# A change to a kernel

A Trainium2 kernel in raw Bass. Each change is traced through the code before it is run; then its result is given, and at the end why.

## The inputs

From the reference program:

~~~python
D_MODEL = 2048
BATCH = 1
SEQ = 256
DEPTH = 1
DEC_BATCH = 8
DEC_SEQ = 4
PAST_LEN = 2048
PAGE_SIZE = 128
RET_HEADS = 4
RET_DK = 256
RET_DV = 512
RET_CHUNK = 128
ROPE_BASE = 10000.0
RET_QK = RET_HEADS * RET_DK
RET_V = RET_HEADS * RET_DV
RWKV_HEADS = 16
RWKV_N = 64
RWKV_W = RWKV_HEADS * RWKV_N
DECAY_LORA = 64
AAA_LORA = 64
GATE_LORA = 160
SHIFT_W = 3 * RWKV_W + DECAY_LORA + AAA_LORA + GATE_LORA
D_FF = 5632
NORM_EPS = 1e-6
GN_EPS_RET = 1e-6
GN_EPS_RWKV = 64e-5
PROJ_W = 2 * RET_QK + 2 * RET_V + SHIFT_W + 2 * D_MODEL
Z_SPLITS = (RET_QK, 2 * RET_QK, 2 * RET_QK + RET_V, 2 * RET_QK + 2 * RET_V,
            2 * RET_QK + 2 * RET_V + SHIFT_W, 2 * RET_QK + 2 * RET_V + SHIFT_W + D_MODEL)
S_SPLITS = (RWKV_W, 2 * RWKV_W, 3 * RWKV_W, 3 * RWKV_W + DECAY_LORA, 3 * RWKV_W + DECAY_LORA + AAA_LORA)
kernel_name = "retention_rwkv7_gated_macaron_step"
_drawn_inputs = setup_inputs
def setup_inputs(seed: int = 0) -> dict:
    key = jax.random.key(seed)
    ks = jax.random.split(key, 32)
    f32 = jnp.float32
    L = DEPTH
    D = D_MODEL
    def nrm(k, shape, s):
        return jax.random.normal(k, shape, f32) * s
    return {
        "x_prompt": nrm(ks[0], (BATCH, SEQ, D), 1.0),
        "x_sample": nrm(ks[1], (DEC_BATCH, DEC_SEQ, D), 1.0),
        "state_ret": nrm(ks[2], (L, DEC_BATCH, RET_HEADS, RET_DK, RET_DV), 0.3),
        "state_rwkv": nrm(ks[3], (L, DEC_BATCH, RWKV_HEADS, RWKV_N, RWKV_N), 0.3),
        "state_shift": nrm(ks[4], (L, DEC_BATCH, SHIFT_W), 1.0),
        "norm_ffn1": 1.0 + nrm(ks[5], (L, D), 0.05),
        "ffn1_w_gu": nrm(ks[6], (L, D, 2 * D_FF), D ** -0.5),
        "ffn1_w_down": nrm(ks[7], (L, D_FF, D), D_FF ** -0.5),
        "norm_mix": 1.0 + nrm(ks[8], (L, D), 0.05),
        "w_in": nrm(ks[9], (L, D, PROJ_W), D ** -0.5),
        "w_ret_o": nrm(ks[10], (L, RET_V, D), RET_V ** -0.5),
        "rwkv_mu": jax.random.uniform(ks[11], (L, SHIFT_W), f32),
        "rwkv_w0": jax.random.uniform(ks[12], (L, RWKV_W), f32, -4.0, 0.0),
        "rwkv_w_up": nrm(ks[13], (L, DECAY_LORA, RWKV_W), 0.5 * DECAY_LORA ** -0.5),
        "rwkv_a0": nrm(ks[14], (L, RWKV_W), 0.5),
        "rwkv_a_up": nrm(ks[15], (L, AAA_LORA, RWKV_W), AAA_LORA ** -0.5),
        "rwkv_g_up": nrm(ks[16], (L, GATE_LORA, RWKV_W), GATE_LORA ** -0.5),
        "rwkv_k_k": 0.85 + nrm(ks[17], (L, RWKV_W), 0.05),
        "rwkv_k_a": 1.0 + nrm(ks[18], (L, RWKV_W), 0.05),
        "rwkv_r_k": nrm(ks[19], (L, RWKV_HEADS, RWKV_N), 0.1),
        "rwkv_ln_w": 1.0 + nrm(ks[20], (L, RWKV_W), 0.05),
        "rwkv_ln_b": nrm(ks[21], (L, RWKV_W), 0.01),
        "w_rwkv_o": nrm(ks[22], (L, RWKV_W, D), RWKV_W ** -0.5),
        "w_out": nrm(ks[23], (L, D, D), D ** -0.5),
        "norm_ffn2": 1.0 + nrm(ks[24], (L, D), 0.05),
        "ffn2_w_gu": nrm(ks[25], (L, D, 2 * D_FF), D ** -0.5),
        "ffn2_w_down": nrm(ks[26], (L, D_FF, D), D_FF ** -0.5),
        "norm_final": 1.0 + nrm(ks[27], (D,), 0.05),
    }
def setup_inputs(seed=0):
    import zlib
    import numpy as np
    out = dict(_drawn_inputs(seed))
    spreads = {}
    factors = {'rwkv_ln_w': 4.606, 'rwkv_ln_b': 25.687, 'norm_ffn2': 3.068}
    for name, (base, spread) in spreads.items():
        noise = np.random.default_rng([zlib.crc32(name.encode()), seed]).standard_normal(out[name].shape)
        drawn = base * np.exp(spread * noise) if base else spread * noise
        out[name] = __import__('jax').numpy.asarray(drawn.astype(out[name].dtype))
    for name, factor in factors.items():
        out[name] = (out[name] * factor).astype(out[name].dtype)
    return out
~~~

## The kernel

This version passes the check below. Parts that the changes do not touch are left out, as marked.

~~~python
from contextlib import ExitStack
import numpy as np
import concourse.bass as bass
from concourse import mybir
F32, F32R = mybir.dt.float32, mybir.dt.float32r
ALU, ACT = mybir.AluOpType, mybir.ActivationFunctionType
P = 128
D = 2048
KT = D // P
FF = 5632
HALF = FF // 2
HT = HALF // P
SEQ, SB, ST = 256, 8, 4
NS = SB * ST
T = SEQ + NS
RH, DK, DV = 4, 256, 512
VT = DV // P
RW = 1024
PAIRS = RW // P
# ... lines 20 to 26 left out
PP = 3 * P + 8
C_W0, C_A0, C_KK, C_KA, C_RK, C_LNW, C_LNB, C_OKA = (3 * P + n for n in range(8))
# ... lines 29 to 31 left out
C_KD = C_QD + SB * NS
C_FOLD = C_KD + 4
LEVELS = (2, 4, 8, 16, 32)
# ... lines 35 to 37 left out
IDLE = 10
MIX_BLOCKS, MIX_PAIRS = 18, 10
GATE_PAIRS = 2 * D // (2 * P)
# ... lines 41 to 54 stand in the diff
    "gh", "upd0", "u_s", "u1", "upd1", "u2", "upd2", "u_s_turned", "u3", "upd3", "upd_s", "out", "out_s", "mean", "var")
RW_ACT = tuple(f"{n}0" for n in EACH_ACT) + ("eye",) + tuple(f"{n}1" for n in EACH_ACT) + ("nv_out",) + tuple(f"y_out{s}" for s in LEVELS) + (
    "h_out", "us_out", "y_out", "y_high", "y_square", "y_root")
RW_DVE = tuple(f"{n}{q}" for q in range(2) for n in EACH_DVE) + ("x1", "xt1") + tuple(
# ... lines 59 to 67 stand in the diff
def each(q):
    return tuple((f"rw_{n}{q}", w) for n, w in EACH_GAPS) + (("rw_" + RW_GAPS[q][0], RW_GAPS[q][1]),)
GAPS = tuple(("ret_" + n, w) for n, w in RET_GAPS) + each(0) + each(1) + tuple(("rw_" + n, w) for n, w in RW_GAPS[2:])
# ... lines 71 to 77 left out
def last_block(j):
    return 2 * j + 1 if j < 8 else 8 + j
def build(nc, d):
    with ExitStack() as ctx:
# ... lines 82 to 90 left out
        psum = ctx.enter_context(nc.psum_tensor("psum", [P, 8, 512], F32))
# ... lines 92 to 110 left out
        scale = sb("scale", [P, T])
# ... lines 112 to 121 left out
        zs = sb("zs", [P, 3, 2, 1 + SEQ + SB * (ST + 1)])
# ... lines 123 to 168 left out
        ksq_hi = sb("ksq_hi", [P, T], F32R, at=place[0])
        bc = sb("bc", [P, T])
        ksq_lo = sb("ksq_lo", [P, T], F32R, at=place[0])
        kc = sb("kc", [P, T])
        ksq = kc
# ... lines 174 to 198 left out
        scores = sb("scores", [P, 384 + NS])
# ... lines 200 to 222 left out
        pp2 = sb("pp", [P, 2, PP])
        s0_2 = sb("s0", [P, 2, SB, N])
        rkv2 = sb("rkv", [P, 2, 3, T])
        rkv = rkv2[:, 0]
# ... lines 227 to 245 left out
        used = sem("used")
        psum_free = [sem("psum_free0"), sem("psum_free1")]
        loaded, mix_loaded = sem("loaded"), sem("mix_loaded")
        spilled, x_back = sem("spilled"), sem("x_back")
# ... lines 250 to 269 left out
        ret_pe, ret_act, ret_dve = sem("ret_pe"), sem("ret_act"), sem("ret_dve")
        rw_pe, rw_act, rw_dve, rw_pool = sem("rw_pe"), sem("rw_act"), sem("rw_dve"), sem("rw_pool")
# ... lines 272 to 274 left out
        zs_used = sem("zs_used")
# ... lines 276 to 286 left out
        def at(steps, name, unit):
            return unit * len(steps) + (steps.index(name) + 1)
# ... lines 289 to 301 left out
            def do(self, ins, wait=True):
                ins.then_inc(self.s, 1)
                self.n += 1
                if wait:
                    self.eng.wait_ge(self.s, self.base + self.n)
# ... lines 307 to 323 left out
        for n in range(2):
            if n:
                lora_ph = phase(2, 2, 1)
                mix_ph = phase(MIX_BLOCKS, MIX_PAIRS, RH)
                gates_ph = phase(GATE_BLOCKS, GATE_PAIRS, 1)
                ret_o_ph = phase(4, 2, PAIRS // 2)
                rw_o_ph = phase(2, 2, PAIRS // 2)
                w_out_ph = phase(4, 2, 4)
# ... lines 332 to 338 left out
        def units_free_of_rwkv(eng, i):
            eng.wait_ge(rw_dve, i * len(RW_DVE) + len(RW_DVE))
# ... lines 341 to 357 left out
        def mixed_in(eng, i, pairs=MIX_PAIRS):
            for s in range(2):
                eng.wait_ge(psum_free[s], i * 5 + (mix_ph[1] // 2 + (pairs + 1 - s) // 2))
        block = ctx.enter_context(nc.Block())
        @block.sync
        def _(sp):
# ... lines 364 to 390 left out
            def store_gate(j):
                sp.wait_ge(gate_z_made, j + 1)
                sp.dma_start(d["gates"][j // PAIRS, j % PAIRS // 2, j % 2], gate_z[:, j % 2, :, :]).then_inc(gate_z_sent[j % 2], 16)
# ... lines 394 to 403 left out
            def load_gate(i, j, n):
                wait(sp, gate_used, i * 2 + (n * PAIRS + j - 1))
                sp.dma_start(gate_m[:, j, :, :], d["gates"][n, i, j]).then_inc(gate_back[j], 16)
# ... lines 407 to 425 left out
        def _(pe):
# ... lines 427 to 430 left out
            def pair(i, ph, j, g, nblk, nk, hi, lo, widths=(P, P), ready=None, halves=False, between=None, unit=8):
# ... lines 432 to 435 left out
                for jj in range(j, j + nblk):
# ... lines 437 to 453 left out
                    mm.then_inc(used, 1)
# ... lines 455 to 512 left out
            def piece(i, ph, n, q, hi=h_hi, lo=h_lo):
# ... lines 514 to 526 left out
                if q == PARTS - 1:
                    mm.then_inc(used, 1)
            def transpose(out, in_, n=P):
                return pe.transpose(out, in_, ident[0:n, 0:n])
            def retention(h, weave):
                def step(mm):
                    mm.then_inc(ret_pe, 1)
                def after(s, steps, name):
                    pe.wait_ge(s, at(steps, name, h))
# ... lines 536 to 539 left out
                wait(pe, rw_act, h * len(RW_ACT))
# ... lines 541 to 585 left out
                after(ret_act, RET_ACT, "o_s0")
                for m in range(VT):
                    out = psum[:, 4 + m // 2, (m % 2) * SEQ:(m % 2 + 1) * SEQ]
                    pe.matmul(out, v_tok[:, 0, m * P:(m + 1) * P], scores[:, 0:SEQ], start=(m % 2 == 0), stop=False,
                              skip_group_check=True)
                    mm = pe.matmul(out[:, P:SEQ], v_tok[:, 1, m * P:(m + 1) * P], scores[:, SEQ:384], start=False,
# ... lines 592 to 600 left out
                after(ret_act, RET_ACT, "state0")
                pe.sem_inc(parted, 1)
                pe.matmul(psum[0:NS, 6, :], scores[0:NS, 384:384 + NS], v_tok_s[:, :], start=True, stop=False,
                          skip_group_check=True)
                cross(1, 6)
                after(ret_act, RET_ACT, "state1")
# ... lines 607 to 611 left out
                after(ret_act, RET_ACT, "o_s1")
# ... lines 613 to 627 left out
            def rwkv(i, weave):
                def step(mm):
                    mm.then_inc(rw_pe, 1)
                def after(s, steps, name):
                    pe.wait_ge(s, at(steps, name, i))
                def mixed(q):
                    if q:
                        after(rw_dve, RW_DVE, "masked_s0")
                    after(rw_dve, RW_DVE, f"up_low{q}")
                    triple = ((up_hi, lora_hi), (up_hi, lora_lo), (up_lo, lora_hi))
                    for n, (up, low) in enumerate(triple):
                        for v, bank in ((halves[0], 4), (halves[1], 5)):
                            pe.matmul(psum[:, bank, 0:T], up[v, 0, :], low[v, 0, :], start=(n == 0), stop=(n == 2))
                    for n, (up, low) in enumerate(triple):
                        pe.matmul(psum[:, 6, 0:T], up[:, 1, :], low[:, 1, :], start=(n == 0), stop=False)
                    step(pe.matmul(psum[:, 6, 0:T], up_hi[0:3 * GATE1, 2, :], lora_3[:, :], start=False, stop=True))
                    weave(f"rw_lora{q}")
                    after(rw_dve, RW_DVE, f"square_low{q}")
                    pe.matmul(psum[:, 7, 0:T], head_w[:, :], ksq_hi[:, :], start=True, stop=False)
                    step(pe.matmul(psum[:, 7, 0:T], head_w[:, :], ksq_lo[:, :], start=False, stop=True))
                    weave(f"rw_kk_sum{q}")
                    weave(f"rw_kk_root{q}")
                    after(rw_dve, RW_DVE, f"rk_low{q}")
# ... lines 651 to 654 left out
                    src = [ar[:, q, 0], bc[:, :], kc[:, :], rkv2[:, q, 2]]
                    for n in (3, 2, 0, 1):
                        if n == 0:
                            after(rw_dve, RW_DVE, f"abk{q}")
# ... lines 659 to 667 left out
                    after(rw_act, RW_ACT, f"turned_s{q}")
                    after(rw_dve, RW_DVE, f"bonus{q}")
# ... lines 670 to 684 left out
                    after(rw_act, RW_ACT, f"turned_out{q}")
# ... lines 686 to 715 left out
                after(rw_act, RW_ACT, "eye")
                before = "x1", "xt1"
                for s in LEVELS:
                    after(rw_pool, RW_POOL, f"lm{s}")
                    after(rw_dve, RW_DVE, before[0])
                    if s == 2:
                        after(rw_act, RW_ACT, "nv_out")
# ... lines 723 to 894 left out
        def _(act):
            ch = Chain(act, act_chain)
            def split(n, first, cols=BLK):
                slot = first % 2
                act.wait_ge(raw_landed[slot], n * 8 + 16 * (first // 2 + 1))
                wait(act, used, n + (first - 1))
                act.activation(w_hi[:, slot, 0:cols], raw[:, slot, 0:cols], ACT.Copy).then_inc(hi_made, 2)
            def split_parts(n, first):
                slot = first % 2
                act.wait_ge(raw_landed[slot], n * 8 + 16 * (first // 2 + 1))
                wait(act, used, n + (first - 1))
# ... lines 906 to 910 left out
            def root(r):
                act.wait_ge(mean_made, r + 1)
                act.activation(scale[:, :], psum[:, 4, 0:T], ACT.Sqrt, bias=eps_c[:, 0:1]).then_inc(root_made, 1)
            def gain(r, k):
                hi = (h_hi, xg_hi, h_hi, x)[r]
                act.activation(hi[:, k, :], x[:, k, :], ACT.Copy, scale=gains[:, r, k:k + 1]).then_inc(gained, 1)
# ... lines 917 to 927 left out
            def first_square(pairs):
                for k in pairs:
                    act.activation(first_sq[:, 2 * k:2 * k + 2, :], x[:, 2 * k:2 * k + 2, :], ACT.Square).then_inc(first_squares, 1)
# ... lines 931 to 940 left out
            def feed(n):
                for f in range(2):
                    (b, g), (bd, _) = ffn[n][f]
                    done = (2 * n + f) * (HT // 2)
                    gates = done
# ... lines 946 to 948 left out
                    def up(i):
# ... lines 950 to 959 left out
                        if is_first(i) and f == 0:
                            if n == 0:
                                root_begins()
                            root(2 * n)
                            split(4, b)
                        act.wait_ge(gate_scaled, i + (gates + 1))
# ... lines 966 to 992 left out
            root(1)
            for k in range(KT):
                act.wait_ge(normed, k + 1)
# ... lines 996 to 1002 stand in the diff
                ch.do(act.activation(dst[0:w, 0:tiles, 1:1 + SEQ], psum[0:w, s:s + tiles, 0:SEQ], ACT.Copy), wait=False)
                sample = dst[0:w, 0:tiles, 1 + SEQ:].rearrange("p a (b t) -> p a b t", t=ST + 1)
                for a in range(tiles):
                    ins = act.activation(sample[:, a, :, 1:], psum[0:w, s + a, SEQ:T].rearrange("p (b t) -> p b t", t=ST),
                                         ACT.Copy)
                    if a < tiles - 1:
                        ch.do(ins, wait=False)
                ins.then_inc(psum_free[g % 2], 1)
            act.wait_ge(lora_shifted, 1)
            ch.do(act.activation(rkv[0:64, 0, :], rkv[0:64, 0, :], ACT.Tanh), wait=False)
            ch.do(act.activation(rkv[:, 1, :], rkv[:, 1, :], ACT.Sigmoid), wait=False)
            ch.do(act.activation(rkv[0:3 * GATE1, 2, :], rkv[0:3 * GATE1, 2, :], ACT.Sigmoid))
            ch.do(act.activation(lora_hi[:, :, :], rkv[:, 0:2, :], ACT.Copy), wait=False)
            act.activation(lora_3[:, :], rkv[0:3 * GATE1, 2, :], ACT.Copy).then_inc(lora_high, 1)
            act.wait_ge(mix_loaded, 16 * MIX_LOADS)
            act.activation(head_w[:, :], head_raw[:, :], ACT.Copy).then_inc(head_made, 1)
            def read_out(i, ph, j):
                if j in (3, 4) or ph is mix_ph and j < 3:
                    return
                b, g = ph
                act.wait_ge(used, i * MIX_BLOCKS + (b + last_block(j) + 1))
# ... lines 1024 to 1026 left out
                if j < 3:
                    return z_copy(zs[:, j], 2, g + j)
                elif j < 7:
                    ins = act.activation(vg[:, 0, 2 * (j - 5):2 * (j - 5) + 2, :], psum[:, s:s + 2, 0:T], ACT.Copy)
                elif j == 7:
# ... lines 1032 to 1035 left out
            def piece(i, ph, n, q):
                if q == 0:
                    split_parts(i * MIX_BLOCKS, ph[0] + n + 1)
                if q == PARTS - 1:
                    for j in range(MIX_PAIRS - 1):
                        if last_block(j) == n:
                            read_out(i, ph, j)
            def gates_piece(n, q):
# ... lines 1044 to 1046 left out
                if q == PARTS - 1 and n % 2 == 1:
                    j = n // 2
                    if j < 2:
                        act.wait_ge(zs_used, RH)
                    act.wait_ge(used, b + n + 1)
# ... lines 1052 to 1056 left out
            def retention(h, weave):
                def step(ins):
                    ins.then_inc(ret_act, 1)
                def after(s, steps, name):
                    act.wait_ge(s, at(steps, name, h))
                after(ret_pe, RET_PE, "turned")
                step(act.activation(v_tok[:, :, :], psum[:, 6:8, :], ACT.Copy))
                act.wait_ge(rc_landed, h * 16 + 16)
                for tt in range(2):
                    ins = act.activation(k_tok[:, tt, :], psum[:, 4, tt * 256:(tt + 1) * 256], ACT.Copy,
                                         scale=rc[:, C_KD + tt:C_KD + tt + 1])
                    step(ins) if tt else ch.do(ins, wait=False)
                ch.do(act.activation(v_3[:, :], psum[0:3 * NS, 5, :], ACT.Copy), wait=False)
                step(act.activation(v_tok_s[:, :], psum[0:NS, 5, :], ACT.Copy))
                read_out(h, mix_ph, MIX_PAIRS - 1)
                weave("ret_turned")
                after(ret_pe, RET_PE, "scores")
                ch.do(act.activation(k_s[:, :], psum[0:3 * NS, 4, 0:256], ACT.Copy, scale=rc[0:3 * NS, C_KD + 2:C_KD + 3]))
# ... lines 1075 to 1097 left out
                    send(bb)
                after(ret_dve, RET_DVE, "o_sample_back")
                after(ret_act, RET_ACT, "o_prompt_out")
# ... lines 1101 to 1111 stand in the diff
            def rwkv(i, weave, final=False):
                def step(ins):
                    ins.then_inc(rw_act, 1)
                def after(s, steps, name):
                    act.wait_ge(s, at(steps, name, i))
# ... lines 1117 to 1128 stand in the diff
                    ch.do(act.activation(decays[:, 0, :], csum[:, 0, :], ACT.Exp, scale=-KAPPA), wait=False)
                    ch.do(act.activation(decays[:, 1, :], csum[:, 0, :], ACT.Exp, scale=KAPPA), wait=False)
                    step(act.activation(decays[:, 2, :], csum[:, 1, :], ACT.Exp, scale=-KAPPA))
                    weave(f"rw_kk_sum{q}")
                    after(rw_dve, RW_DVE, f"kk_max{q}")
                    step(act.activation(kn[:, :], kn[:, :], ACT.Sqrt))
                    after(rw_dve, RW_DVE, f"rk{q}")
# ... lines 1136 to 1141 left out
                    after(rw_pe, RW_PE, f"turned{q}")
# ... lines 1143 to 1146 left out
                    if not q:
                        ch.do(act.activation(xm[:, :, :], eye[:, :].unsqueeze(1).broadcast_to([P, NB, CH]), ACT.Copy), wait=False)
                        step(act.activation(xt[:, 1:NB, :], eye[:, :].unsqueeze(1).broadcast_to([P, NB - 1, CH]), ACT.Copy))
                    if not q:
                        act.wait_ge(pp_landed[1], i * 32 + 32)
                        after(rw_dve, RW_DVE, "masked0")
                        step(act.activation(up_hi[:, :, :], pp2[:, 1, 0:3 * P].rearrange("p (a m) -> p a m", m=P), ACT.Copy))
# ... lines 1154 to 1157 left out
                ch.do(act.activation(nv[:, 1:NB, :].rearrange("p a b -> p (a b)"), psum[:, 4, :], ACT.Copy), wait=False)
# ... lines 1159 to 1172 left out
                ch.do(act.activation(hs[:, :, 1, :], ar[:, :, 1, SEQ:T], ACT.Copy), wait=False)
                after(rw_pe, RW_PE, "gh")
                ch.do(act.activation(hs[:, :, 0, :], psum[:, 6:8, 256:256 + NS], ACT.Copy), wait=False)
# ... lines 1176 to 1178 left out
                for q in range(2):
                    ins = act.activation(us[:, q, :, :].rearrange("p a (b t) -> p b a t", t=ST),
                                         psum[:, 7, 320 + 64 * q:384 + 64 * q].rearrange("p (b a t) -> p b a t", a=2, t=ST), ACT.Copy)
                    step(ins) if q else ch.do(ins, wait=False)
# ... lines 1183 to 1185 left out
                for h in range(2):
                    dst = ysb[:, :, 0:SEQ].rearrange("p q (a h t) -> p h q a t", a=2, h=2)[:, h]
                    ins = act.activation(dst, psum[:, 6 + h, 0:256].rearrange("p (q a t) -> p q a t", q=2, a=2), ACT.Copy)
                    step(ins) if h else ch.do(ins, wait=False)
                after(rw_dve, RW_DVE, "y")
                step(act.activation(y_hi[:, :, :], ysb[:, :, :], ACT.Copy))
                weave("rw_out")
                after(rw_dve, RW_DVE, "centred")
                ch.do(act.activation(ysq[:, :, :], yc[:, :, :], ACT.Square))
# ... lines 1195 to 1202 left out
            for n in range(5, MIX_BLOCKS):
                for q in range(PARTS):
                    piece(0, mix_ph, n, q)
            def with_projections(i):
                def mine(n, q):
                    if (n, q) == (last_block(0), PARTS - 1):
                        act.wait_ge(zs_used, i + 1)
# ... lines 1210 to 1249 left out
        def _(dve):
            ch = Chain(dve, dve_chain)
            do = ch.do
            def split_half(n, first, half):
                slot, c = first % 2, slice(half * BLK // 2, (half + 1) * BLK // 2)
                dve.wait_ge(hi_made, n * 2 + (2 * first + half + 1))
                dve.tensor_tensor(w_lo[:, slot, c], raw[:, slot, c], w_hi[:, slot, c].bitcast(F32), ALU.subtract).then_inc(lo_made, 1)
            def split(n, first, cols=BLK):
                slot = first % 2
                dve.wait_ge(hi_made, n * 2 + 2 * (first + 1))
                dve.tensor_tensor(w_lo[:, slot, 0:cols], raw[:, slot, 0:cols], w_hi[:, slot, 0:cols].bitcast(F32),
                                  ALU.subtract).then_inc(lo_made, 2)
# ... lines 1262 to 1264 left out
            def gain_low(r, k):
                hi, lo = ((h_hi, h_lo), (xg_hi, xg_lo), (h_hi, h_lo))[r]
                dve.wait_ge(gained, r * KT + k + 1)
                dve.scalar_tensor_tensor(out=lo[:, k, :], in0=x[:, k, :], scalar=gains[:, r, k:k + 1],
                                         in1=hi[:, k, :].bitcast(F32), op0=ALU.mult, op1=ALU.subtract).then_inc(gained_lo, 1)
# ... lines 1270 to 1288 left out
            def feed(n):
                for f in range(2):
                    (b, g), (bd, gd) = ffn[n][f]
                    done = (2 * n + f) * (HT // 2)
                    gates = done
                    def product(i):
                        dve.wait_ge(used, i * 4 + (b + 4))
                        wait(dve, hidden_lo, i + done)
                        s = 2 * ((g + 1) % 2)
                        dve.tensor_tensor(prod[:, :, :], psum[:, s:s + 2, 0:T], twice(scale), ALU.mult).then_inc(up_scaled, 1)
                        dve.wait_ge(up_scaled, i + (done + 1))
                        dve.sem_inc(psum_free[(g + 1) % 2], 1)
                        dve.wait_ge(gate_made, i + (gates + 1))
                        dve.tensor_tensor(prod[:, :, :], prod[:, :, :], gate[:, :, :], ALU.mult).then_inc(hidden, 1)
                    def scale_gate(i):
                        dve.wait_ge(used, i * 4 + (b + 2))
                        wait(dve, hidden, i + done)
                        s = 2 * (g % 2)
                        dve.tensor_tensor(gate[:, :, :], psum[:, s:s + 2, 0:T], twice(scale), ALU.mult).then_inc(gate_scaled, 1)
                        dve.wait_ge(gate_scaled, i + (gates + 1))
                        dve.sem_inc(psum_free[g % 2], 1)
                    def low(i):
                        dve.wait_ge(hidden_hi, i + (done + 1))
                        pr = bass.ds(i * 2, 2)
                        dve.tensor_tensor(g_lo[:, pr, :], prod[:, :, :], g_hi[:, pr, :].bitcast(F32),
                                          ALU.subtract).then_inc(hidden_lo, 1)
# ... lines 1315 to 1342 left out
                        add(4, 8, bd, gd, DOWN, 0.5, 2 * n + 1, None if n else lora_ph[0])
            def twice(v):
                return v[:, :].unsqueeze(1).broadcast_to([P, 2, T])
# ... lines 1346 to 1351 stand in the diff
                                                op0=ALU.mult, op1=ALU.add))
                    dve.sem_inc(psum_free[(g + j) % 2], 1)
                    if r is None:
# ... lines 1355 to 1382 left out
                if r is None:
                    ch.loop(times, body, 2)
# ... lines 1385 to 1399 left out
            def shift(out, tmp, z, mu):
                do(dve.tensor_tensor(tmp[:, 0:SEQ], z[:, 0:SEQ], z[:, 1:1 + SEQ], ALU.subtract), wait=False)
                zq = samples(z[:, 1 + SEQ:])
                tq, oq = (v[:, SEQ:T].rearrange("p (b t) -> p b t", t=ST) for v in (tmp, out))
                do(dve.tensor_tensor(tq, zq[:, :, 0:ST], zq[:, :, 1:], ALU.subtract))
# ... lines 1405 to 1407 left out
            def z_scaled(dst, tiles, g, w=P, bank=None):
                s = 2 * (g % 2) if bank is None else bank
                do(dve.tensor_tensor(dst[0:w, 0:tiles, 1:1 + SEQ], psum[0:w, s:s + tiles, 0:SEQ],
                                     scale[0:w, 0:SEQ].unsqueeze(1).broadcast_to([w, tiles, SEQ]), ALU.mult), wait=False)
                per_token = scale[0:w, SEQ:T].rearrange("p (b t) -> p b t", t=ST)
                for a in range(tiles):
                    do(dve.tensor_tensor(samples(dst[0:w, a, 1 + SEQ:])[:, :, 1:],
                                         psum[0:w, s + a, SEQ:T].rearrange("p (b t) -> p b t", t=ST), per_token, ALU.mult),
                       wait=(a == tiles - 1))
                if bank is None:
                    dve.sem_inc(psum_free[g % 2], 1)
            def lora_z(k):
                w = P if k < 2 else 3 * GATE1
                return w, zs[0:w, 1 + k // 2, k % 2, :]
            def shift_lora(k):
                w, z = lora_z(k)
                do(dve.tensor_copy(samples(z[:, 1 + SEQ:])[:, :, 0], lpk[0:w, k * SB:(k + 1) * SB]))
# ... lines 1425 to 1430 stand in the diff
            dve.wait_ge(lora_landed, 16)
            dve.tensor_tensor(lora_w[:, :, :], lora_w[:, :, :], gains[:, 1, :].unsqueeze(2).broadcast_to([P, KT, GATE1]),
                              ALU.mult).then_inc(lora_gained, 1)
            tile(0)
            for k in range(KT):
# ... lines 1436 to 1440 left out
                dve.tensor_tensor(h_lo[:, k, :], prod[:, k % 2, :], h_hi[:, k, :].bitcast(F32), ALU.subtract).then_inc(normed_lo, 1)
                if k in FIRST_MIX:
                    split(0, mix_ph[0] + FIRST_MIX.index(k))
                if k == 2:
                    do(dve.memset(zs[:, :, :, 0:1], 0.0), wait=False)
                    do(dve.memset(last[:, :, :], 0.0), wait=False)
                    dve.wait_ge(used, b + 2)
                    z_scaled(zs[:, 1], 2, g)
                elif k == 7:
                    dve.wait_ge(strips_made, 1)
# ... lines 1451 to 1464 stand in the diff
            dve.sem_inc(lora_shifted, 1)
            dve.sem_inc(last_made, 1)
            z_main(1)
            def low_lora():
                dve.wait_ge(lora_high, 1)
                do(dve.tensor_tensor(lora_lo[:, :, :], rkv[:, 0:2, :], lora_hi[:, :, :].bitcast(F32), ALU.subtract), wait=False)
                third = slice(2 * GATE1, 3 * GATE1)
                dve.tensor_tensor(lora_3[third, :], rkv[third, 2, :], lora_3[third, :].bitcast(F32), ALU.subtract).then_inc(lora_made, 1)
            def up_low(q, i):
                dve.wait_ge(rw_act, at(RW_ACT, f"up_high{q}", i))
                do(dve.tensor_tensor(up_lo[:, :, :], pp2[:, q, 0:2 * P].rearrange("p (a m) -> p a m", m=P),
                                     up_hi[:, 0:2, :].bitcast(F32), ALU.subtract), wait=False)
# ... lines 1477 to 1482 stand in the diff
                s = 2 * ((g + j) % 2)
                factor = 1.0 if j == 3 else DK ** -0.5
# ... lines 1485 to 1489 left out
                do(dve.tensor_tensor(qk[:, 2 * (j - 3), :], rot[:, 0, :], rot[:, 1, :], ALU.subtract))
# ... lines 1491 to 1494 left out
            def piece(i, ph, n, q):
                if q in LOW_AT:
                    split_half(i * MIX_BLOCKS, ph[0] + n + 1, LOW_AT.index(q))
                if q == PARTS - 1 and n in (last_block(3), last_block(4)):
                    rotate(i, ph, 3 if n == last_block(3) else 4)
                if q == PARTS - 1 and n == last_block(2) and ph is mix_ph:
                    z_main(2)
            def shift_pair(i, q, a):
                z = zs[:, a, q, :]
                do(dve.tensor_copy(samples(z[:, 1 + SEQ:])[:, :, 0], shp[:, q, a * SB:(a + 1) * SB]))
                shift(rkv2[:, q, a, :], rot[:, a % 2, :], z, shp[:, q, 3 * SB + a:3 * SB + a + 1])
# ... lines 1506 to 1508 left out
            def shifts_end(i):
                dve.wait_ge(last_sent, i * 16 + 16)
                for a in range(3):
                    for q in range(2):
                        z = zs[:, a, q, :]
                        do(dve.tensor_copy(last[:, 2 * a + q, 0:1], z[:, SEQ:SEQ + 1]), wait=False)
                        do(dve.tensor_copy(last[:, 2 * a + q, 1:], samples(z[:, 1 + SEQ:])[:, :, ST]), wait=(a + q == 3))
                dve.sem_inc(zs_used, 1)
                dve.sem_inc(last_made, 1)
            def retention(h, weave):
                def after(s, steps, name):
                    dve.wait_ge(s, at(steps, name, h))
                def step(ins):
                    ins.then_inc(ret_dve, 1)
# ... lines 1523 to 1528 left out
                after(ret_act, RET_ACT, "v_s_out")
                step(dve.tensor_tensor(v_3[NS:2 * NS, :], psum[NS:2 * NS, 5, :], v_3[NS:2 * NS, :].bitcast(F32), ALU.subtract))
                weave("ret_turned")
                after(ret_pe, RET_PE, "scores")
                do(dve.tensor_tensor(scores[:, 0:SEQ], psum[:, 6, 0:SEQ], rc[:, 0:SEQ], ALU.mult), wait=False)
                do(dve.tensor_tensor(scores[:, SEQ:384], psum[:, 7, 0:P], rc[:, 0:P], ALU.mult), wait=False)
                step(dve.tensor_tensor(scores[0:NS, 384:384 + NS], psum[0:NS, 7, P:P + NS], rc[0:NS, 384:384 + NS], ALU.mult))
                after(ret_act, RET_ACT, "k_s_out")
                rest = slice(2 * NS, 3 * NS)
                step(dve.tensor_tensor(k_3[rest, :], k_s[rest, :], k_3[rest, :].bitcast(F32), ALU.subtract))
# ... lines 1539 to 1562 left out
                step(dve.tensor_copy(o_T[:, :, SEQ:T], psum[:, 6, 0:VT * NS].rearrange("p (m t) -> p m t", m=VT)))
                weave("ret_o_turned")
                after(ret_act, RET_ACT, "squared")
# ... lines 1566 to 1571 stand in the diff
                after(ret_act, RET_ACT, "root")
                do(dve.reciprocal(r_scale[:, :], r_scale[:, :]))
                step(dve.tensor_tensor(o_ret[:, bass.ds(h * VT, VT), :], o_T[:, :, :],
# ... lines 1575 to 1577 left out
            def retention_low(n):
                for k in range(3 * n, min(3 * n + 3, RH * VT)):
                    dve.wait_ge(o_hi, k + 1)
                    dve.tensor_tensor(or_lo[:, k, :], o_ret[:, k, :], or_hi[:, k, :].bitcast(F32), ALU.subtract).then_inc(o_lo, 1)
            def rwkv(i, weave, final=False):
                def after(s, steps, name):
                    dve.wait_ge(s, at(steps, name, i))
                def step(ins):
                    ins.then_inc(rw_dve, 1)
                def mul(out, a, b, wait=True):
                    do(dve.tensor_tensor(out, a, b, ALU.mult), wait=wait)
                def mixed(q):
                    pp, rkv = pp2[:, q], rkv2[:, q]
                    def c(n):
# ... lines 1592 to 1599 stand in the diff
                    weave(f"rw_lora{q}")
                    after(rw_pe, RW_PE, f"kk_sum{q}")
                    after(rw_dve, RW_DVE, f"summed{q}")
# ... lines 1603 to 1606 left out
                    after(rw_act, RW_ACT, f"exps{q}")
# ... lines 1608 to 1611 left out
                    after(rw_act, RW_ACT, f"rk_high{q}")
                    step(dve.tensor_tensor(rk_lo[:, :], rk[:, :], rk_hi[:, :].bitcast(F32), ALU.subtract))
                    weave(f"rw_kk_root{q}")
                    after(rw_act, RW_ACT, f"root{q}")
                    do(dve.reciprocal(kn[:, :], kn[:, :]))
                    do(dve.scalar_tensor_tensor(out=kk[:, :], in0=k_, scalar=c(C_KK), in1=kn[:, :], op0=ALU.mult, op1=ALU.mult))
# ... lines 1618 to 1650 left out
                after(rw_act, RW_ACT, "eye")
# ... lines 1652 to 1659 left out
                for n, s in enumerate(LEVELS):
# ... lines 1661 to 1672 left out
                    after(rw_dve, RW_DVE, f"x{s}")
# ... lines 1674 to 1720 left out
                step(dve.tensor_tensor(yc[:, :, :], ysb[:, :, :], psum[:, 6:8, 0:T], ALU.subtract))
                after(rw_act, RW_ACT, "y_square")
                step(dve.tensor_tensor(y_lo[:, :, :], ysq[:, :, :], ysq_hi[:, :, :].bitcast(F32), ALU.subtract))
# ... lines 1724 to 1726 left out
                after(rw_act, RW_ACT, "y_root")
# ... lines 1728 to 1730 left out
                for q in range(2):
                    do(dve.scalar_tensor_tensor(out=yc[:, q, :], in0=yc[:, q, :], scalar=pp2[:, q, C_LNW:C_LNW + 1],
                                                in1=y_rms[:, q, :], op0=ALU.mult, op1=ALU.mult), wait=(q == 1))
                for q in range(2):
                    do(dve.scalar_tensor_tensor(out=yc[:, q, :], in0=yc[:, q, :], scalar=pp2[:, q, C_LNB:C_LNB + 1],
                                                in1=bonus[:, q, :], op0=ALU.add, op1=ALU.add), wait=(q == 1))
                step(dve.tensor_tensor(o_rw[:, bass.ds(i * 2, 2), :], yc[:, :, :], gz[:, :, :], ALU.mult))
                after(rw_dve, RW_DVE, "done")
# ... lines 1739 to 1743 left out
            for n in range(4, MIX_BLOCKS):
                if n == 8:
                    low_lora()
                for q in range(PARTS):
                    piece(0, mix_ph, n, q)
# ... lines 1749 to 1760 left out
            def product(i, j, n):
                b, g, per = (*ret_o_ph, 2) if n == 0 else (*rw_o_ph, 1)
                s = 2 * ((g + j) % 2)
                dve.wait_ge(used, i * (2 * per) + (b + (j + 1) * per))
# ... lines 1765 to 1776 left out
            def merged_rest(i, j):
                pr = bass.ds(i * 4 + 2 * j, 2)
                dve.wait_ge(merged_hi, i * 2 + (j + 1))
                dve.tensor_tensor(m_lo[:, pr, :], prod_m[:, :, :], m_hi[:, pr, :].bitcast(F32), ALU.subtract).then_inc(merged_lo, 1)
            def ret_o(i):
# ... lines 1782 to 1790 left out
                if is_first(i):
                    for k in range(PAIRS):
                        dve.wait_ge(o_hi, RH * VT + k + 1)
                        dve.tensor_tensor(ow_lo[:, k, :], o_rw[:, k, :], ow_hi[:, k, :].bitcast(F32), ALU.subtract).then_inc(o_lo, 1)
            loop(dve, PAIRS // 2, ret_o)
            split(0, rw_o_ph[0])
            product(PAIRS // 2 - 1, 1, 0)
            split(0, rw_o_ph[0] + 1)
            for n in range(PAIRS):
# ... lines 1800 to 1806 stand in the diff
            dve.wait_ge(gained, 4 * KT)
            for n in range(KT // 2):
                pr = slice(2 * n, 2 * n + 2)
                dve.tensor_tensor(x[:, pr, :], x[:, pr, :], twice(scale), ALU.mult).then_inc(normed, 1)
        @block.gpsimd
        def _(pool):
            for dst, src in ((mean_w, "mean_w"), (ident, "ident")):
                pool.dma_start(dst[:], d[src]).then_inc(loaded, 16)
            pool.wait_ge(used, lora_ph[0])
# ... lines 1816 to 1825 left out
            pool.wait_ge(used, mix_ph[0] + 6)
# ... lines 1827 to 1830 left out
            def bring_pair(i, q, p):
                move(pp2[:, q, :], d["pp"][p], pp_landed[q])
                move(s0_2[:, q, :, :], d["s0"][p], pp_landed[q])
            def bring_pairs(i):
                pool.wait_ge(rw_dve, at(RW_DVE, "done", i))
# ... lines 1836 to 1842 left out
            def mix_step(i, final=False):
                if i:
# ... lines 1845 to 1847 left out
                    pool.wait_ge(rw_dve, at(RW_DVE, "centred", i - 1))
# ... lines 1849 to 1854 left out
                for e in range(2):
                    pool.wait_ge(ret_act, at(RET_ACT, f"state{e}", i))
                    move(d["ret_p"][i, e], s_out[:, e, :], rp_sent)
                units_free_of_retention(pool, i)
                for n, s in enumerate((1,) + LEVELS):
                    if s == 1:
                        pool.wait_ge(rw_dve, at(RW_DVE, "masked_s1", i))
                    elif s == 2:
                        pool.wait_ge(rw_dve, at(RW_DVE, "x1", i))
# ... lines 1864 to 1874 left out
                pool.wait_ge(rw_dve, at(RW_DVE, "u_s", i))
# ... lines 1876 to 1881 left out
                pool.wait_ge(rw_dve, at(RW_DVE, "s4", i))
                for q in range(2):
                    move(d["rwkv_p"][i * 2 + q], st[:, 3, q, :], wp_sent[q])
                pool.wait_ge(rw_dve, at(RW_DVE, "s_s", i))
# ... lines 1886 to 1895 left out
            move(shp[:, :, :], d["shp"][1], shp_landed)
            for i in range(RH):
                mix_step(i, i == RH - 1)
# ... lines 1899 to 1905 stand in the diff
    i = np.arange(P)
    j, i = np.meshgrid(i, i, indexing="ij")
    jc, ic = j[:, :CH] % CH, i[:, :CH]
# ... lines 1909 to 1940 left out
def kernel(**inputs):
# ... lines 1942 to 2024 left out
    d["gates"] = nc.dram_tensor("gates", (2, PAIRS // 2, 2, P, 2, T), F32).ap()
# ... lines 2026 to 2039 left out
~~~

## The check

Each version is built for the chip and then run in the instruction-level simulator with its race detector on. The run must end, and the outputs must be finite and agree with the reference within bounds. A version can fail by a data race, a semaphore race, a deadlock, NaN or inf, wrong values, a read of memory that it has not written, or a refusal by the build. The simulator fills memory that was never written with NaN and refuses most reads of bytes that still belong to an earlier tile. The race detector takes semaphore waits and drains, with what follows from them, as order. Queue order serves between TensorE's matmuls and transposes, except in the row-tile case below; on another engine it does not order a compute instruction's write after an earlier compute instruction's read, whatever the distance. It also counts as data races, when nothing orders them, two engines on one PSUM bank and 32-partition quadrant, reads included; two matmuls from different row tiles of one tiling mode into one bank and quadrant; and two Pool instructions in which different Q7 cores both read or both write the same 16 partitions, the cores being counted from each operand's start partition. A wait on an engine's compute instruction covers its earlier compute instructions. Most reads of SBUF or PSUM bytes last written under another tensor's name are refused, padding included.

## Change 1, to the kernel above

~~~diff
--- before.py
+++ after.py
@@ -41,14 +41,14 @@
 GATE_BLOCKS = 2 * GATE_PAIRS
 PARTS = 16
 LOW_AT = (3, 10)
-FIRST_MIX = (2, 6, 10, 14)
+FIRST_MIX = (2, 5, 8, 11, 14)
 RET_PE = ("turned", "scores", "cross0") + tuple(
     f"kv_s{b}{e}" for b in range(4) for e in "eo") + ("o_prompt", "kv0", "kv1", "cross1") + tuple(
     f"kv_s{b}{e}" for b in range(4, SB) for e in "eo") + ("o_turned", "norm")
 RET_ACT = ("v_out", "k_out", "v_s_out", "k_s_out", "o_s0", "o_prompt_out", "state0", "state1", "o_s1", "squared", "root")
 RET_DVE = ("q_owned", "v_parts", "masked", "k_parts", "k_owned0", "k_owned1", "o_sample_back", "summed", "done")
 EACH_PE = ("lora", "kk_sum", "bonus", "turned", "prods", "prods_s")
-EACH_ACT = ("up_high", "gates", "square", "exps", "root", "rk_high", "turned_s", "turned_out")
+EACH_ACT = ("up_high", "square", "gates", "exps", "root", "rk_high", "turned_s", "turned_out")
 EACH_DVE = ("up_low", "square_low", "summed", "kk_max", "rk", "rk_low", "abk", "bonus", "masked", "masked_s")
 RW_PE = tuple(f"{n}{q}" for q in range(2) for n in EACH_PE) + ("x1", "nv") + tuple(
     f"{w}{s}" for s in LEVELS for w in ("y", "d")) + (
@@ -59,9 +59,9 @@
     f"{x}{s}" for s in LEVELS[:-1] for x in ("xm", "x")) + (f"x{LEVELS[-1]}",) + (
     "u0", "s1", "u1", "s2", "u2", "s3", "u_s", "u3", "s4", "s_add", "s_s", "y", "y_low", "centred", "y_square_low", "done")
 RW_POOL = ("lm1", "lm2", "lm4", "v_own") + tuple(f"lm{s}" for s in LEVELS[2:]) + ("u_own",)
-RET_GAPS = (("turned", 2.6), ("scores", 4.2), ("kv_s0", 1.1), ("kv_s1", 1.1), ("kv_s2", 1.1), ("kv_s3", 1.4), ("kv1", 5.6),
+RET_GAPS = (("turned", 2.6), ("scores", 4.2), ("kv_s0", 1.1), ("kv_s1", 1.1), ("kv_s2", 1.1), ("kv_s3", 1.4), ("kv1", 6.2),
             ("kv_s4", 1.1), ("kv_s5", 1.1), ("kv_s6", 1.1), ("o_turned", 2.2), ("summed", 1.4), ("norm", 0.6))
-EACH_GAPS = (("lora", 3.1), ("kk_sum", 3.6), ("kk_root", 3.9), ("kk_exps", 1.6), ("kk_bonus", 1.6), ("turned", 1.7))
+EACH_GAPS = (("lora", 2.8), ("kk_sum", 3.6), ("kk_root", 3.9), ("kk_exps", 1.6), ("kk_bonus", 1.5), ("turned", 1.7))
 RW_GAPS = (("prods_s0", 2.1), ("prods_s1", 4), ("x1", 2.2), ("y2", 0.9), ("d2", 0.9), ("y4", 0.9), ("d4", 0.9), ("y8", 0.9),
            ("d8", 0.9), ("y16", 0.9), ("d16", 0.9), ("y32", 0.9), ("d32", 0.6), ("gh", 1.2), ("upd0", 0.5), ("u1", 0.6), ("upd1", 0.8),
            ("u2", 0.6), ("upd2", 0.8), ("u3", 0.6), ("upd3", 0.6), ("upd_s", 1.2), ("out", 1.8), ("mean", 2.9), ("var", 1))
@@ -996,7 +996,6 @@
                 act.activation(h_hi[:, k, :], prod[:, k % 2, :], ACT.Copy).then_inc(normed_hi, 1)
                 if k in FIRST_MIX:
                     split(0, mix_ph[0] + FIRST_MIX.index(k))
-            split(0, mix_ph[0] + 4)
             split(0, mix_ph[0] + 5)
             def z_copy(dst, tiles, g, w=P):
                 s = 2 * (g % 2)
@@ -1101,11 +1100,16 @@
                 step(act.activation(o_sq[:, :, :], o_T[:, :, :], ACT.Square))
                 act.wait_ge(pp_landed[0], h * 32 + 32)
                 act.activation(up_hi[:, :, :], pp2[:, 0, 0:3 * P].rearrange("p (a m) -> p a m", m=P), ACT.Copy).then_inc(rw_act, 1)
+                act.wait_ge(zs_used, h + 1)
+                square(0)
                 weave("ret_o_turned")
                 weave("ret_summed")
                 after(ret_pe, RET_PE, "norm")
                 step(act.activation(r_scale[:, :], psum[:, 7, 0:T], ACT.Sqrt, bias=eps_c[:, 0:1], scale=float(D // DV)))
                 weave("ret_norm")
+            def square(q):
+                ch.do(act.activation(ksq[:, :], rkv2[:, q, 1, :], ACT.Square, scale=pp2[:, q, C_KK:C_KK + 1]))
+                act.activation(ksq_hi[:, :], ksq[:, :], ACT.Copy).then_inc(rw_act, 1)
             def retention_high(n):
                 for k in range(3 * n, min(3 * n + 3, RH * VT)):
                     act.activation(or_hi[:, k, :], o_ret[:, k, :], ACT.Copy).then_inc(o_hi, 1)
@@ -1117,12 +1121,12 @@
                 def mixed(q):
                     pp, rkv = pp2[:, q], rkv2[:, q]
                     c = lambda n: pp[:, n:n + 1]
+                    if q:
+                        after(rw_dve, RW_DVE, "masked_s0")
+                        square(1)
                     after(rw_pe, RW_PE, f"lora{q}")
                     ch.do(act.activation(wa[:, 0, :], psum[:, 4, 0:T], ACT.Sigmoid, bias=c(C_W0)), wait=False)
                     step(act.activation(wa[:, 1, :], psum[:, 5, 0:T], ACT.Sigmoid, bias=c(C_A0)))
-                    act.wait_ge(zs_used, i + 1)
-                    ch.do(act.activation(ksq[:, :], rkv[:, 1, :], ACT.Square, scale=c(C_KK)))
-                    step(act.activation(ksq_hi[:, :], ksq[:, :], ACT.Copy))
                     weave(f"rw_lora{q}")
                     after(rw_dve, RW_DVE, f"summed{q}")
                     ch.do(act.activation(gz[:, q, :], psum[:, 6, 0:T], ACT.Copy), wait=False)
@@ -1346,6 +1350,8 @@
             def add(times, per, b, g, cols, factor, r=None, following=None):
                 def take(i, j):
                     dve.wait_ge(used, i * per + (b + (j + 1) * per // 2))
+                    if r == 2:
+                        dve.wait_ge(x_back, i * 32 + 16 * (j + 1))
                     s = 2 * ((g + j) % 2)
                     pr = bass.ds(i * 4 + 2 * j, 2)
                     do(dve.scalar_tensor_tensor(out=x[:, pr, :], in0=psum[:, s:s + 2, 0:T], scalar=factor, in1=x[:, pr, :],
@@ -1425,6 +1431,9 @@
                 shift(rkv[0:w, k, :], rot[0:w, k % 2, :], z, lpk[0:w, 3 * SB + k:3 * SB + k + 1])
                 do(dve.tensor_copy(last[0:w, k, 0:1], z[:, SEQ:SEQ + 1]), wait=False)
                 do(dve.tensor_copy(last[0:w, k, 1:], samples(z[:, 1 + SEQ:])[:, :, ST]))
+            def z_main(j):
+                dve.wait_ge(used, mix_ph[0] + last_block(j) + 1)
+                z_scaled(zs[:, j], 2, mix_ph[1] + j)
             def tile(k):
                 dve.scalar_tensor_tensor(out=prod[:, k % 2, :], in0=x[:, k, :], scalar=gains[:, 1, k:k + 1], in1=scale[:, :],
                                          op0=ALU.mult, op1=ALU.mult).then_inc(normed, 1)
@@ -1451,14 +1460,11 @@
                     do(dve.tensor_copy(rot[:, 0, :], psum[:, 2 * ((g + 1) % 2), 0:T]))
                     dve.sem_inc(psum_free[(g + 1) % 2], 1)
                     dve.sem_inc(strips_out, 1)
-            def z_main(j):
-                dve.wait_ge(used, mix_ph[0] + last_block(j) + 1)
-                z_scaled(zs[:, j], 2, mix_ph[1] + j)
-            z_main(0)
+                elif k == 13:
+                    z_main(0)
             dve.wait_ge(mix_loaded, 16 * MIX_LOADS)
             dve.wait_ge(strips_joined, 1)
             shift_lora(0)
-            split(0, mix_ph[0] + 4)
             shift_lora(1)
             z_scaled(zs[:, 2], 1, g + 1, 3 * GATE1, 5)
             shift_lora(2)
@@ -1477,6 +1483,9 @@
                 mid = slice(GATE1, 2 * GATE1)
                 dve.tensor_tensor(up_hi[mid, 2, :], pp2[mid, q, 2 * P:3 * P], up_hi[mid, 2, :].bitcast(F32),
                                   ALU.subtract).then_inc(rw_dve, 1)
+            def square_low(q, i):
+                dve.wait_ge(rw_act, at(RW_ACT, f"square{q}", i))
+                dve.tensor_tensor(ksq_lo[:, :], ksq[:, :], ksq_hi[:, :].bitcast(F32), ALU.subtract).then_inc(rw_dve, 1)
             def rotate(i, ph, j):
                 b, g = ph
                 dve.wait_ge(used, i * MIX_BLOCKS + (b + last_block(j) + 1))
@@ -1566,6 +1575,7 @@
                 do(dve.tensor_tensor(o_sq[:, 0:2, :], o_sq[:, 0:2, :], o_sq[:, 2:4, :], ALU.add))
                 step(dve.tensor_tensor(o_sq[:, 0, :], o_sq[:, 0, :], o_sq[:, 1, :], ALU.add))
                 up_low(0, h)
+                square_low(0, h)
                 weave("ret_summed")
                 mixed_in(dve, h)
                 do(dve.tensor_tensor(o_T[:, :, :], o_T[:, :, :], vg[:, 1, :, :], ALU.mult), wait=False)
@@ -1592,8 +1602,8 @@
                         return pp[:, n:n + 1]
                     r_, k_, v_ = (rkv[:, n, :] for n in range(3))
                     do(dve.tensor_scalar(c(C_OKA), c(C_KA), -1.0, 1.0, ALU.mult, ALU.add), wait=False)
-                    after(rw_act, RW_ACT, f"square{q}")
-                    step(dve.tensor_tensor(ksq_lo[:, :], ksq[:, :], ksq_hi[:, :].bitcast(F32), ALU.subtract))
+                    if q:
+                        square_low(1, i)
                     after(rw_act, RW_ACT, f"gates{q}")
                     do(dve.tensor_tensor_scan(csum[:, 0, :], run_m[:, :], wa[:, 0, :], 0.0, ALU.mult, ALU.add))
                     step(dve.tensor_tensor(csum[:, 1, :], csum[:, 0, :], wa[:, 0, :], ALU.subtract))
@@ -1800,7 +1810,6 @@
                 product(n // 2, n % 2, 1)
                 split(0, rw_o_ph[0] + n + 2)
                 merged_rest(n // 2, n % 2)
-            dve.wait_ge(x_back, 16 * (KT // 2))
             add(4, 4, *w_out_ph, BLK, 1.0, 2, ffn[1][0][0][0])
             feed(1)
             inverse_root(3)
@@ -1899,7 +1908,9 @@
             mixing_over(pool)
             pool.wait_ge(spilled, 16)
             for k in range(KT // 2):
-                pool.wait_ge(used, rw_o_ph[0] + k)
+                pool.wait_ge(used, w_out_ph[0] + 2 * k - 2)
+                if k:
+                    pool.wait_ge(x_back, 16 * k)
                 pool.dma_start(x[:, 2 * k:2 * k + 2, :], d["spill"][:, 2 * k:2 * k + 2, :]).then_inc(x_back, 16)
 def consts():
     f = np.float32
~~~

### Trace

1. The hunks in order.
 - Constants: `FIRST_MIX` grows to five entries. `EACH_ACT` puts "square" before "gates". Three gap weights change.
 - ACT prologue: `split(0, mix_ph[0] + 4)` after the k loop goes.
 - ACT retention: gains a `zs_used` wait and `square(0)` (`ksq`, `ksq_hi`, `rw_act`).
 - ACT `mixed`: `square(1)` moves ahead of the `lora1` wait; the old square and its `zs_used` wait go.
 - DVE `take`: gains a per-pair `x_back` wait when r is 2.
 - DVE prologue: `z_main` is defined earlier, `z_main(0)` runs at k == 13, split 4 moves into the loop.
 - DVE: `square_low` is new, called in retention for q = 0 and in `mixed` for q = 1.
 - DVE tail: the global `x_back` wait goes.
 - Pool: the x reload waits on a later `used` value and on its own previous `x_back`.

2. Do the five splits keep their counts? Splits 0..4 now fall at k = 2, 5, 8, 11, 14 on both engines, and both out-of-loop split-4 calls are gone. ACT adds 2 to `hi_made` per split in order, and DVE waits 2*(first+1). Split 5 stays after the loop on ACT. Each block is split once on each engine, in ascending order.

3. Can a split inside the loop block h tiles that PE needs in order to release it? ACT's split for index n waits `used` >= mix+n-1. At n = 4, k = 14, that means blocks 0..2 are done while `h_hi[15]` is not yet made. If blocks 0..2 read h, this is a deadlock. But pairs 0..2 are drained by `z_main`, through `z_scaled`, which multiplies by `scale` after the product. `h_hi` already contains `scale` through `tile`, so these pairs must use the unscaled `xg_hi`/`xg_lo`. The old index 3 at k = 14 confirms it: it needed blocks 0 and 1, a whole pair, before tile 15.

4. PSUM slots for that: with two slots, mix pair 0 takes the slot of lora pair g, which `z_scaled(zs[:, 1], 2, g)` frees at k = 2. Pair 1 takes the other slot, freed at k = 7 by `dve.sem_inc(psum_free[(g + 1) % 2], 1)`. Block 2's low split is DVE's at k = 8. So block 2 can finish before ACT reaches k = 14, and block 1, split at k = 5, before k = 11. No cycle shows in the printed waits. PE's and SP's issue lists are left out.

5. `z_main(0)` at DVE k = 13 waits `used` >= mix+2, blocks 0 and 1. Their low splits are at k = 2 and 5, both earlier on DVE. It writes `zs[:, 0]`; the lora uses `zs[:, 1]` and `zs[:, 2]`. The k = 2 memset touches column 0 only, and `z_scaled` writes from column 1. `scale` has been read by `tile` already. Freeing pair 0's slot earlier lets PE start pair 2 in banks 0..3; the later lora read is bank 5. `def z_main` now precedes its call, and k = 13 is a separate `elif` from k = 2 and 7.

6. Do step names match the increment order? `RW_ACT` for q = 0 is up_high0, square0, gates0. ACT retention issues `up_hi` with an inc, then `ksq_hi` with an inc, then rwkv steps gates0. For q = 1: eye, then up_high1 in the `if not q` part, then `square(1)`, then gates1. `RW_DVE` has up_low0, square_low0, summed0: `up_low(0, h)`, `square_low(0, h)`, then the csum step. For q = 1 the position of `square_low` in `mixed` is the old one. Every index agrees.

7. Could ACT's new `act.wait_ge(zs_used, h + 1)` hang, with DVE raising it only later? ACT's `mine` already waits `zs_used` at i+1 at block 1's last piece, the 32nd of 288. The gaps total about 82, so this falls near 9, around the kv_s weaves (2.6 + 4.2 + 1.1 + 1.1 = 9.0). That is well ahead of "ret_o_turned". For the final head `gates_piece` waits `zs_used` >= RH early too. DVE therefore raises it before needing "root". DVE's `square_low(0, h)` needs square0, which ACT issues before its "ret_o_turned" weave and without needing DVE's "summed". No cycle.

8. Are `square(0)`'s operands ready? `pp2[:, 0]` follows the `pp_landed[0]` wait just above. `rkv2[:, 0, 1]` follows `zs_used`, the same order the removed line relied on. `ch.do` waits for `ksq` before the copy reads it. `square` is a closure name resolved at call time, after its definition.

9. Does writing `ksq` (= `kc`) and `ksq_hi` early overwrite live data? The likely aliases are `bc` with `ksq_hi`, and `kc` with `ksq_lo`. Head h-1's PE reads of them precede "o_s1" and the turned steps in PE order, and ACT has waited on PE's retention steps. Its DVE reads precede "o_sample_back", also waited. Whether those bytes overlap a retention tensor that is still live lies in the left-out allocation; nothing printed shows such an overlap.

10. `square(1)` waits masked_s0 rather than lora1. PE itself waits masked_s0 before lora1. The masking consumes PE's products of q = 0, so PE's reads of `bc` and `kc` are complete, and so are DVE's earlier ones. masked_s0 depends on no later ACT step. `pp2[:, 1]` landed before up_high1. DVE's `square_low` waits square1, and PE's kk_sum still waits square_low.

11. Reload of x. Pool waits `used` >= w_out-2, w_out, ..., w_out+12 for k = 0, 1, ..., 7. With `rw_o_ph = phase(2, 2, PAIRS // 2)`, eight blocks, w_out = rw_o+8, so k = 0 waits rw_o+6 against rw_o+0 before. Every wait is later than the old one, so no write comes sooner onto bytes PE still reads.

12. Is the `x_back` count unambiguous? The DMA page of the Trainium skill warns that two DMAs sharing a semaphore can satisfy a partial wait. Here pool waits 16*k before issuing k, so only one is in flight. DVE's waits are 16, 32, ..., 3*32+32 = 128, exactly the eight transfers. Pair k is `pr` = i*4+2*j = 2k, the tiles reloaded by DMA k.

13. Deadlock there? DVE's take k has already waited `used` >= b+2k+2; pool's k needs only b+2k-2, and the chain of earlier reloads needs less. So the DMA always proceeds. `r == 2` is only the w_out add: feed passes 2n+1 for its final add. Later readers of x follow DVE's take.

14. The gap weights shift the sum by about -0.2 of 82, moving pieces by a few. `qk` is rewritten only at about 44 % and `vg` at about 67 %, while retention's share ends near 31 %.

15. Weighing: no fault found. The riskiest access is `square(0)` writing `ksq_hi` and `kc` inside retention. ACT's waits on ret_pe and o_sample_back close it against the previous head; the unseen overlay is the residual risk. A pass is forecast, with a data race next.

Verdict before the run: it passes the check (chance of passing: 77 in 100).

### Result

The version failed with a data race.

~~~text
PsumBankConflict: PSUM bank conflict (core 0): PE WRITE(psum) and the earlier Activation READ(psum) both use PSUM bank 7, partitions 0-31, and nothing orders them: the earlier instruction is Activation instruction #347 and engine PE is only synchronized with Activation instructions through #344.
Prior Instruction I-15592 : ACT Activation wait:S[ret_pe]>=25 out=[dt.float32@sb_r_scale_105_set:[[288, 128], [1, 288]]] in=[dt.float32@psum_set+3584:[[4096, 128], [1, 288]], dt.float32@sb_eps_c_58_set:[[2, 128], [1, 1]], 4, 0] func=ActivationFunctionType.Sqrt  update:S[ret_act]++1
Current Instruction I-4779 :  PE Matmult wait:S[rw_dve]>=2 out=[dt.float32@psum_set+3584:[[4096, 128], [1, 288]]] in=[dt.float32r@sb_ksq_hi_110_set:[[288, 128], [1, 288]], dt.float32r@sb_head_w_55_set:[[128, 128], [1, 128]]] start_tensor_calc=True stop_tensor_calc=False tile_size=(128, 128) tile_position=(0, 0) 
~~~

## Trying a fix

The PE write in bank 7 waits rw_dve>=2, which is `square_low0`: it is the first `kk_sum0` matmul of head 0. The ACT reader waits ret_pe>=25; `RET_PE` has 3+8+4+8+2 = 25 names, so it follows "norm" and is the "root" Sqrt of `psum[:, 7, 0:T]`. Before the change ACT issued `square0` after "root", so PE's wait for `square_low0` covered that read. The moved `square(0)` precedes ACT's wait for "norm" and "root", and `square_low(0, h)` waits for neither, so the count of 2 no longer says anything about "root". PE must wait for "root" itself before `kk_sum0`. Waiting there leaves the early square and the `lora0` matmuls alone. `lora0` in banks 4 to 6 keeps its old wait. For q = 1, `square1` still follows ACT's earlier instructions, so that `kk_sum1` needs nothing.

~~~diff
--- before.py
+++ after.py
@@ -643,4 +643,6 @@
                     step(pe.matmul(psum[:, 6, 0:T], up_hi[0:3 * GATE1, 2, :], lora_3[:, :], start=False, stop=True))
                     weave(f"rw_lora{q}")
+                    if not q:
+                        after(ret_act, RET_ACT, "root")
                     after(rw_dve, RW_DVE, f"square_low{q}")
                     pe.matmul(psum[:, 7, 0:T], head_w[:, :], ksq_hi[:, :], start=True, stop=False)
~~~

"root" is the eleventh of the eleven `RET_ACT` names, so the wait asks for 11 in head 0 and covers the Sqrt read. It needs only PE's "norm" and weaves that PE has already passed, and the old order demanded the same, so no cycle is expected. The next head's increments of `ret_act` follow later PE work. The remaining risk is an unseen overlay of `ksq` or `ksq_hi`, or a later fault in the x reload that this one hid. Chance of passing: 85 in 100.

The patched version passed the check.

The run confirms the cure: the wait on "root" restores the order that PE's wait used to carry, and no second fault shows; the patched version was not run on a chip. It puts `kk_sum0`, and with it what PE issues behind it, after "root", as the old order did; the early `square(0)` and `lora0` stay free of the wait. The overlay and x-reload risks in the forecast raised no report. The change's hunks were tested only together.

## Why change 1 failed

A wait on an engine's compute instruction covers its earlier compute instructions, and nothing later. The check's rules state the first part, and the message shows the second: PE was synchronized with Activation only through #344, and the read is #347. Before the change ACT issued square0 in `mixed`, behind "root" in its own stream, and DVE's subtraction waited for square0. PE's unchanged wait therefore carried an order with the bank's last reader that no line spelled out.

The PSUM page of the Trainium skill says that the hardware neither arbitrates nor stalls: a TensorE write meeting a ScalarE read in one bank and quadrant raises `PSUM_COLLISION`. An earlier write would also replace the norm sums. A chip can therefore be harmed; whether the two overlap in time there was not run.

The trace in hindsight. Step 10, on q = 1, closes with "PE's kk_sum still waits square_low", which is true. No step asked, for q = 0, which ACT instructions that unchanged wait used to cover. Steps 7 to 9 looked at `square(0)` only for hangs, for its operands and for SBUF bytes, and no step visited bank 7.

The printed code was enough to suspect it, though the weaves and the end of PE's retention are left out. The hunk shows `square(0)` above `after(ret_pe, RET_PE, "norm")` and the Sqrt, and PE's `mixed` shows only `after(rw_dve, RW_DVE, f"square_low{q}")` between the `lora0` weave and its write to bank 7. The wait of the lora matmuls on up_low0 precedes "root" too, so it gives no cover.

Step 15 named the `ksq_hi` overlay as the riskiest access; the message does not concern it, and the patched version passed with that write where the change put it. Steps 7 and 14 take the gap total as about 82. The printed weights sum to 85.0, and retention's 25.2 is about 30 %, not 31 %. Neither slip changes a finding.

To carry over. When a producer step moves earlier on its engine, list every wait on it, direct or through another engine, and check which earlier instructions of that engine those waits used to cover, PSUM bank reads included.
